# A change to a kernel

A Trainium2 kernel in Tile. Each change is traced through the code before it is run; then its result is given, and at the end why.

## The inputs

From the reference program:

~~~python
D_MODEL = 1024
BATCH = 1
SEQ = 512
DEPTH = 2
EPS = 1e-6
D_FF = 2816
CONV_WIDTH = 4
D_RG = D_MODEL // 2
RG_BLOCKS = 8
RG_C = 8.0
ML_HEADS = 4
D_ML = D_MODEL // 2
ML_HEAD_DIM = D_ML // ML_HEADS
ML_CHUNK = 128
D_AB_IN = 2 * D_RG + 4 * D_ML + 2 * ML_HEADS
NSA_HEADS = 16
NSA_GROUPS = 4
NSA_HEAD_DIM = 64
NSA_KV = NSA_GROUPS * NSA_HEAD_DIM
NSA_WIDTH = NSA_HEADS * NSA_HEAD_DIM
CMP_BLOCK = 32
CMP_STRIDE = 16
CMP_HIDDEN = 256
SEL_BLOCK = 64
SEL_TOPN = 8
WINDOW = 256
NSA_QBLOCK = 64
NSA_BRANCHES = 3
D_NSA_IN = NSA_WIDTH + 6 * NSA_KV + NSA_BRANCHES * NSA_HEADS
FORCED_SCORE = 1e6
N_EVEN = (DEPTH + 1) // 2
N_ODD = DEPTH // 2
kernel_name = "hybrid_rglru_mlstm_nsa_macaron"
~~~

The reference program's inputs, by name, type and shape:

~~~text
x: float32 [1, 512, 1024]
ffn1_norm: float32 [2, 1024]
ffn1_w_gu: float32 [2, 1024, 5632]
ffn1_w_down: float32 [2, 2816, 1024]
mix_norm: float32 [2, 1024]
ffn2_norm: float32 [2, 1024]
ffn2_w_gu: float32 [2, 1024, 5632]
ffn2_w_down: float32 [2, 2816, 1024]
ab_w_in: float32 [1, 1024, 3080]
rg_conv_w: float32 [1, 4, 512]
rg_conv_b: float32 [1, 512]
rg_w_r: float32 [1, 8, 64, 64]
rg_b_r: float32 [1, 512]
rg_w_i: float32 [1, 8, 64, 64]
rg_b_i: float32 [1, 512]
rg_lambda: float32 [1, 512]
ml_conv_w: float32 [1, 4, 1024]
ml_conv_b: float32 [1, 1024]
ml_b_i: float32 [1, 4]
ml_b_f: float32 [1, 4]
ml_norm: float32 [1, 512]
ab_w_out: float32 [1, 1024, 1024]
nsa_w_in: float32 [1, 1024, 2608]
nsa_pe_k: float32 [1, 32, 64]
nsa_k_w1: float32 [1, 2048, 256]
nsa_k_b1: float32 [1, 256]
nsa_k_w2: float32 [1, 256, 64]
nsa_pe_v: float32 [1, 32, 64]
nsa_v_w1: float32 [1, 2048, 256]
nsa_v_b1: float32 [1, 256]
nsa_v_w2: float32 [1, 256, 64]
nsa_b_gate: float32 [1, 48]
nsa_w_out: float32 [1, 1024, 1024]
final_norm: float32 [1024]
~~~

## The kernel

This version passes the check below. Parts that the changes do not touch are left out, as marked.

~~~python
import math
from contextlib import ExitStack
import concourse.bass as bass
import concourse.tile as tile
from concourse import mybir
F32 = mybir.dt.float32
F32R = mybir.dt.float32r
AF = mybir.ActivationFunctionType
OP = mybir.AluOpType
P = 128
T = 512
NT = T // P
D = 1024
KT = D // P
DFF = 2816
JT = DFF // P
EPS = 1e-6
BIG = 1e30
CW = 1024
BW = 4 * 516
RAWB = 2
AHEAD = 60
PSB = 4
NCMP = 31
PRM = {}
def _prm_columns():
    n = 0
    for name, w in (
        ("ffn1_norm0", 8), ("ffn1_norm1", 8), ("mix_norm0", 8), ("mix_norm1", 8),
        ("ffn2_norm0", 8), ("ffn2_norm1", 8), ("final_norm", 8),
        ("rg_conv_w", 16), ("rg_conv_b", 4), ("rg_b_r", 4), ("rg_b_i", 4), ("rg_lambda", 4),
        ("ml_conv_w", 32), ("ml_conv_b", 8), ("ml_norm", 4), ("ml_b_i", 1), ("ml_b_f", 1),
        ("k_b1", 2), ("v_b1", 2), ("pe_k", 16), ("pe_v", 16), ("b_gate", 1),
    ):
        PRM[name] = n
        n += w
    return n
NPRM = _prm_columns()
def build(tc, a, out, stages=("f0a", "ab", "f0b", "f1a", "nsa", "f1b")):
    nc = tc.nc
    with ExitStack() as ctx:
        cp = ctx.enter_context(tc.tile_pool(name="cp", bufs=1))
        bp = ctx.enter_context(tc.tile_pool(name="bp", bufs=1))
        wp = ctx.enter_context(tc.tile_pool(name="wp", bufs=3))
        tp = ctx.enter_context(tc.tile_pool(name="tp", bufs=2))
        pp = ctx.enter_context(tc.tile_pool(name="pp", bufs=8, space=bass.MemoryType.PSUM))
        X = [cp.tile([P, T], F32, name=f"X{i}", tag=f"X{i}") for i in range(KT)]
        prm = cp.tile([P, NPRM], F32, name="prm")
        ones = cp.tile([P, 2], F32, name="ones")
        ident = cp.tile([P, P], F32, name="ident")
        acc = cp.tile([P, T], F32, name="acc")
        R = cp.tile([P, T], F32, name="R")
        Rcol = cp.tile([P, NT], F32, name="Rcol")
        def blk(i, dt, name):
            return bp.tile([P, BW], dt, name=name, tag=f"b{i}")
        def slots(blocks, dt, name):
            return [t[:, s * T:(s + 1) * T] for t in (blk(b, dt, f"{name}{b}") for b in blocks) for s in range(4)]
        def col(name, i=0, rows=P):
            c = PRM[name] + i
            return prm[:rows, c:c + 1]
        def psum():
            return pp.tile([P, T], F32, name="ps", bufs=PSB)
        def psum3():
            return pp.tile([P, T], F32, name="pf", bufs=1)
        def psum2():
            return pp.tile([P, T], F32, name="pt", bufs=7 - PSB)
        nc.sync.dma_start(prm, a["prm"])
        nc.vector.memset(ones, 1.0)
        nc.gpsimd.memset(ident, 0.0)
        nc.gpsimd.affine_select(out=ident, in_=ident, compare_op=OP.not_equal, fill=1.0,
                                base=0, pattern=[[-1, P]], channel_multiplier=1)
        def operand(b):
            x = slots((b, b + 1, b + 2, b + 3), F32R, "x")
            return x[:8], x[8:]
        def prep(i, g, x, sq=True):
            gc = col(g, i)
            xh, xl = x[0][i], x[1][i]
            nc.scalar.activation(xh, X[i], AF.Copy, scale=gc)
            nc.vector.scalar_tensor_tensor(xl, X[i], gc, xh.bitcast(F32), op0=OP.mult, op1=OP.subtract)
            if sq:
                square(i)
        def square(i):
            if i == 0:
                nc.scalar.activation(acc, X[i], AF.Square)
            else:
                sq = tp.tile([P, T], F32, name="t2", bufs=3)
                nc.scalar.activation(sq, X[i], AF.Square)
                nc.gpsimd.tensor_add(acc, acc, sq)
        def rsqrt(dst, ms):
            t = tp.tile([P, 16], F32, name="rt")[:, :ms.shape[1]]
            nc.scalar.activation(t, ms, AF.Sqrt)
            nc.vector.reciprocal(dst, t)
            nc.vector.tensor_mul(t, dst, dst)
            nc.vector.tensor_mul(t, t, ms)
            nc.vector.tensor_scalar(t, t, -0.5, 1.5, op0=OP.mult, op1=OP.add)
            nc.vector.tensor_mul(dst, dst, t)
        def rms():
            ps = psum()
            for t in range(NT):
                nc.tensor.matmul(ps[:, 2 * t:2 * t + 2], acc[:, t * P:(t + 1) * P], ones, start=True, stop=True)
            ms = tp.tile([P, NT], F32, name="ms")
            nc.vector.tensor_scalar(ms, ps[:, 0:2 * NT:2], 1.0 / D, EPS, op0=OP.mult, op1=OP.add)
            rsqrt(Rcol, ms)
            ps = psum()
            for t in range(NT):
                nc.tensor.matmul(ps[:, t * P:(t + 1) * P], Rcol[:, t:t + 1].to_broadcast([P, P]), ident,
                                 start=True, stop=True)
            nc.scalar.activation(R, ps, AF.Copy)
        def wraw(src, n=CW):
            raw = wp.tile([P, CW], F32, name="raw", bufs=RAWB)
            nc.sync.dma_start(raw[:, :n], src)
            return raw
        def wload(src, n=CW, eng=None):
            with tc.high_priority(offset=AHEAD):
                raw = wraw(src, n)
                hi = wp.tile([P, CW], F32R, name="whi")
                lo = wp.tile([P, CW], F32R, name="wlo")
                nc.scalar.activation(hi[:, :n], raw[:, :n], AF.Copy)
                (eng or nc.vector).tensor_sub(lo[:, :n], raw[:, :n], hi[:, :n].bitcast(F32))
            return hi, lo
        def mm3(ps, wh, wl, xh, xl, start, stop):
            nc.tensor.matmul(ps, wh, xh, start=start, stop=False)
            nc.tensor.matmul(ps, wh, xl, start=False, stop=False)
            nc.tensor.matmul(ps, wl, xh, start=False, stop=stop)
        def proj(src, x, eng=None, ps=None):
            hi, lo = wload(src, eng=eng)
            ps = ps or psum()
            for k in range(KT):
                mm3(ps, hi[:, k * P:(k + 1) * P], lo[:, k * P:(k + 1) * P], x[0][k], x[1][k],
                    k == 0, k == KT - 1)
            return ps
        early = {}
        def ahead(x, name, ids):
            for i in ids:
                early[name, i] = proj(a[name][i], x)
            rms()
        def fm(x, name, i, eng=None, ps=None):
            return early.pop((name, i), None) or proj(a[name][i], x, eng, ps)
        def proj_tok(src, x):
            pss = [psum() for _ in range(NT)]
            for c in range(KT // 2):
                hi, lo = wload(src[c])
                for kk in range(2):
                    k = 2 * c + kk
                    wh, wl = hi[:, kk * T:(kk + 1) * T], lo[:, kk * T:(kk + 1) * T]
                    for t in range(NT):
                        xh = x[0][k][:, t * P:(t + 1) * P]
                        xl = x[1][k][:, t * P:(t + 1) * P]
                        nc.tensor.matmul(pss[t], xh, wh, start=k == 0, stop=False)
                        nc.tensor.matmul(pss[t], xl, wh, start=False, stop=False)
                        nc.tensor.matmul(pss[t], xh, wl, start=False, stop=k == KT - 1)
            return pss
        def ffn(wgu, wd, x, hb, nxt):
            hs = slots(hb, F32R, "h")
            HH, HL = hs[0::2], hs[1::2]
            for j in range(JT):
                gh, gl = wload(wgu[j, 0])
                uh, ul = wload(wgu[j, 1])
                pg, pu = psum(), psum2()
                seq = [(k, w) for k in range(KT) for w in range(2)]
                if j:
                    seq.sort(key=lambda e: e[1])
                for k, w in seq:
                    ks = slice(k * P, (k + 1) * P)
                    ps, hi, lo = ((pg, gh, gl), (pu, uh, ul))[w]
                    mm3(ps, hi[:, ks], lo[:, ks], x[0][k], x[1][k], k == 0, k == KT - 1)
                if j == 0:
                    rms()
                t1 = tp.tile([P, T], F32, name="t1", bufs=3)
                t2 = tp.tile([P, T], F32, name="t2", bufs=3)
# ... lines 171 to 174 left out
                hh, hl = HH[j], HL[j]
                nc.scalar.activation(hh, t2, AF.Copy)
                nc.vector.tensor_sub(hl, t2, hh.bitcast(F32))
            for i in range(KT):
                ps = psum()
                for c0 in range(0, JT, 8):
                    n = min(8, JT - c0)
                    hi, lo = wload(wd[i, :, c0 * P:(c0 + n) * P], n * P)
                    for k in range(n):
                        kk = c0 + k
                        mm3(ps, hi[:, k * P:(k + 1) * P], lo[:, k * P:(k + 1) * P], HH[kk], HL[kk],
                            kk == 0, kk == JT - 1)
                nc.vector.scalar_tensor_tensor(X[i], ps, 0.5, X[i], op0=OP.mult, op1=OP.add)
                nxt(i)
        def out_proj(w, yh, yl, nxt, lead):
            for i0, n in ((0, lead), *((i, 1) for i in range(lead, KT))):
                ts = [(i, *wload(w[i]), psum()) for i in range(i0, i0 + n)]
                for half in range(2):
                    for _, hi, lo, ps in ts:
                        for k in range(4 * half, 4 * half + 4):
                            mm3(ps, hi[:, k * P:(k + 1) * P], lo[:, k * P:(k + 1) * P], yh[k], yl[k],
                                k == 0, k == KT - 1)
                for i, _, _, ps in ts:
                    nc.vector.tensor_add(X[i], ps, X[i])
                    nxt(i)
        def ab(x, nxt):
            NH = 4
# ... lines 202 to 208 left out
            EP, KQ = slots((15,), F32, "ep"), slots((16,), F32, "kq")
# ... lines 210 to 212 left out
            C = misc[:, :NH * 129].rearrange("p (h e) -> p h e", h=NH)
            h4 = lambda s: s.rearrange("p (h t) -> p h t", h=NH)
            mask = cp.tile([P, P], F32, name="mlmask")
# ... lines 216 to 219 left out
            sp = cp.tile([P, 4], F32, name="sp")
            w1 = cp.tile([P, 4], F32, name="spw1")
            w2 = cp.tile([P, 4], F32, name="spw2")
            w3 = cp.tile([P, 4], F32, name="spw3")
# ... lines 224 to 237 left out
            nc.vector.tensor_scalar(sp, w3, 4.0, None, op0=OP.mult)
            def conv(ps, w, i, n, b, dst, y):
                nc.vector.tensor_mul(y, ps, R)
                nc.scalar.activation(dst, y, AF.Identity, scale=col(w, 3 * n + i), bias=col(b, i))
                for s in range(1, 4):
                    nc.vector.scalar_tensor_tensor(dst[:, s:], y[:, :T - s], col(w, (3 - s) * n + i), dst[:, s:],
                                                   op0=OP.mult, op1=OP.add)
            wg = NUM.rearrange("p c h e -> p (c h e)")[:, :8 * P]
            nc.sync.dma_start(wg, a["rg_gates"])
            def rg_conv(i):
                ps = fm(x, "ab_fm", i)
                y = tp.tile([P, T], F32, name="t2", bufs=3)
                conv(ps, "rg_conv_w", i, 4, "rg_conv_b", rg[i % 2][0], y)
            def rg_scan(i):
                y = tp.tile([P, T], F32, name="t2", bufs=3)
# ... lines 253 to 266 left out
            M, LI, Z, E_ = (misc[q:q + 4, 516:516 + T] for q in (0, 32, 64, 96))
            G, LF, Bc = (misc[q:q + 4, 516 + T:516 + 2 * T] for q in (0, 32, 64))
            EM = misc[0:4, 516 + 2 * T:516 + 3 * T]
            O4 = ones[0:4, 0:1].to_broadcast([4, T])
            gcol = cp.tile([P, NT, 8], F32, name="gcol")
# ... lines 272 to 290 left out
            def gate_cols():
                ps = psum2()
                for c in range(NT):
                    cs = slice(c * P, (c + 1) * P)
                    nc.tensor.transpose(ps[:, c * 8:c * 8 + 4], G[:, cs], ident[:4, :4])
                    nc.tensor.transpose(ps[:, c * 8 + 4:c * 8 + 8], EM[:, cs], ident[:4, :4])
                nc.vector.tensor_copy(gcol, ps[:, :NT * 8])
            def qk(i):
                ps = fm(x, "ab_fm", 5 + i, nc.gpsimd)
                y = tp.tile([P, T], F32, name="t2", bufs=3)
                dst = qT[:, i] if i < 4 else kT[:, i - 4]
                conv(ps, "ml_conv_w", i, 8, "ml_conv_b", dst, y)
                nc.scalar.activation(dst, dst, AF.Silu)
            def out_gate(i):
                ps = fm(x, "ab_fm", 13 + i, nc.gpsimd)
                z = tp.tile([P, T], F32, name="t1", bufs=3)
                nc.vector.tensor_mul(z, ps, R)
                nc.scalar.activation(z, z, AF.Sigmoid)
                nc.vector.tensor_scalar(sig_o[:, i], z, col("ml_norm", i), None, op0=OP.mult)
            def rg_out(i):
                ps = fm(x, "ab_fm", 17 + i, nc.gpsimd)
                z = tp.tile([P, T], F32, name="t1", bufs=3)
                nc.vector.tensor_mul(z, ps, R)
                nc.scalar.activation(z, z, AF.Gelu_apprx_tanh)
                nc.vector.tensor_mul(z, z, hs[i])
                nc.scalar.activation(yah[i], z, AF.Copy)
                nc.vector.tensor_sub(yal[i], z, yah[i].bitcast(F32))
# ... lines 318 to 331 left out
            SC = 128 ** -0.5
            mlast = None
            for c in range(NT):
# ... lines 335 to 342 left out
                mlast = tp.tile([P, NH], F32, name="mlast")
                nc.vector.tensor_copy(mlast, h4(pm)[:, :, P - 1])
                if c:
                    Dt = h4(tp.tile([P, T], F32, name="t2", bufs=3))
# ... lines 347 to 375 left out
            YB = [blk(b, F32R, n)[:, :4 * T].rearrange("p (h t) -> p h t", h=NH) for b, n in ((6, "ybh"), (7, "ybl"))]
            n16 = lambda name: cp.tile([P, NT, NH], F32, name=name)
# ... lines 378 to 392 left out
            for c in range(NT):
# ... lines 394 to 398 left out
                z = h4(tp.tile([P, T], F32, name="t2", bufs=3))
# ... lines 400 to 404 left out
        def nsa(x, nxt):
# ... lines 406 to 408 left out
            KH = slots((4,), F32R, "kh")
            b5, b6, b7 = (blk(b, F32R, f"k{b}") for b in (5, 6, 7))
            KL = [b5[:, m * T:(m + 1) * T] for m in range(2)]
            VC = b5[:, 2 * T:3 * T].rearrange("p (g e) -> p g e", g=NG)
            kw = [t[:, n * 576:(n + 1) * 576] for t in (b6, b7) for n in range(3)]
            KWH, KWL = kw[0:4], kw[4:6]
            V = [t[:, n * 1024:(n + 1) * 1024].rearrange("p (b g e) -> p b g e", b=2, g=NG)
                 for t in (blk(b, F32R, f"v{b}") for b in (8, 9)) for n in range(2)]
            PB = [blk(b, F32, f"pb{b}") for b in (14, 15, 16)]
            TT = [t[:, :5 * 256].rearrange("p (g t) -> p g t", g=5) for t in PB[:2]]
            HID = PB[2][:, 0:4 * 124]
# ... lines 420 to 422 left out
            MC = PB[1][:, 1792:1920].rearrange("p (t n) -> p t n", t=NT)
            PC = [t.rearrange("p (r n) -> p r n", r=2)
                  for t in (PB[1][:, 1920:1984], PB[1][:, 1984:2048], PB[2][:, 1792:1856], PB[2][:, 1856:1920])]
            MS = cp.tile([P, T], F32, name="MS")
            MW = cp.tile([P, 3 * P], F32, name="MW")
            valid0 = cp.tile([P, 2], F32, name="valid0")
# ... lines 429 to 434 left out
            nc.gpsimd.affine_select(out=MW[:, 2 * P:], in_=MW[:, 2 * P:], compare_op=OP.is_ge, fill=BIG,
                                    base=0, pattern=[[-1, P]], channel_multiplier=1)
            nc.gpsimd.memset(MC, 0.0)
            nc.gpsimd.affine_select(out=MC, in_=MC, compare_op=OP.is_ge, fill=BIG,
                                    base=-31, pattern=[[P, NT], [-16, 32]], channel_multiplier=1)
            nc.gpsimd.memset(valid0, 1.0)
            nc.gpsimd.affine_select(out=valid0, in_=valid0, compare_op=OP.is_ge, fill=0.0,
                                    base=-31, pattern=[[0, 2]], channel_multiplier=1)
            nc.sync.dma_start(w2, a["cmp_w2"])
            def cmp_in(kv, m):
                tt = TT[kv]
                ps = fm(x, "nsa_fm", 2 * kv + m)
                for gg in range(2):
                    g, rr = 2 * m + gg, half[gg]
                    nc.vector.tensor_mul(tt[top, g], ps[rr, 0::2], R[rr, 0::2])
                    nc.vector.tensor_mul(tt[bot, g], ps[rr, 1::2], R[rr, 1::2])
            hid = {}
            def cmp_hidden(kv, w1, pe, b1):
                tt = TT[kv]
                nc.gpsimd.memset(tt[:, 4], 0.0)
                nc.gpsimd.tensor_copy(tt[:, 4, 0:16], prm[:, PRM[pe]:PRM[pe] + 16])
                p2 = [psum2(), psum2()]
                for c in range(4):
                    w = wraw(a[w1][c])
                    for q in range(4):
                        n = 4 * c + q
                        for m in range(2):
                            nc.tensor.matmul(p2[m][:, :155].rearrange("p (g n) -> p g n", g=5),
                                             w[:, q * 256 + m * P:q * 256 + (m + 1) * P],
                                             tt[:, :, n:n + 8 * 30 + 1:8], start=n == 0, stop=n == 15)
                    yield
                hid[kv] = []
                for m in range(2):
                    bb = tp.tile([P, 1], F32, name="cb")
                    nc.vector.tensor_add(bb, p2[m][:, 124:125], col(b1, m))
                    ht = HID[:, (2 * kv + m) * 124:(2 * kv + m + 1) * 124]
                    nc.scalar.activation(ht, p2[m][:, :124], AF.Gelu_apprx_tanh, bias=bb)
                    hid[kv].append(ht)
                yield
            def cmp_keys(hid):
                for K in kw:
                    for c0 in (31, 575):
                        nc.scalar.activation(K[:, c0:c0 + 1], MS[:, 0:1], AF.Copy)
                ps = psum2()
                for m in range(2):
                    nc.tensor.matmul(ps[:, :124], w2[:, m * P:(m + 1) * P], hid[m], start=m == 0, stop=m == 1)
                for g in range(NG):
                    rr = half[g % 2]
                    kc = ps[:, g * NCMP:(g + 1) * NCMP]
                    for c0 in (0, 544):
                        d = slice(c0, c0 + NCMP)
                        nc.scalar.activation(KWH[g][:, d], kc, AF.Copy)
                        nc.vector.tensor_sub(KWL[g // 2][rr, d], kc[rr], KWH[g][rr, d].bitcast(F32))
            def cmp_values(hid):
                nc.scalar.activation(VC[0:32], MS[0:32].rearrange("p (g e) -> p g e", g=NG), AF.Copy, scale=0.0)
                ps = psum2()
                for g in range(NG):
                    for m in range(2):
                        nc.tensor.matmul(ps[:NCMP, g * H2:(g + 1) * H2], hid[m][:, g * NCMP:(g + 1) * NCMP],
                                         w2[:, 2 * P + m * H2:2 * P + (m + 1) * H2], start=m == 0, stop=m == 1)
                vc = ps[:NCMP, :256].rearrange("p (g e) -> p g e", g=NG)
                nc.scalar.activation(VC[:NCMP, :, 0:H2], vc, AF.Copy)
                nc.vector.tensor_sub(VC[:NCMP, :, H2:P], vc, VC[:NCMP, :, 0:H2].bitcast(F32))
            def keys(br, m):
                ps = fm(x, "nsa_fm", 4 + 2 * br + m, nc.gpsimd if m else None, psum3() if m else None)
                y = tp.tile([P, T], F32, name="t1", bufs=3)
                nc.vector.tensor_mul(y, ps, R)
                kl = KL[m] if br == 0 else KWL[m][:, 32:544]
                for gg in range(2):
                    g, own, oth = 2 * m + gg, half[gg], half[1 - gg]
                    kh = KH[g] if br == 0 else KWH[g][:, 32:544]
                    nc.scalar.activation(kh[own], y[own], AF.Copy)
                    nc.scalar.activation(kh[oth], y[own], AF.Copy)
                    nc.vector.tensor_sub(kl[own], y[own], kh[own].bitcast(F32))
            def values():
                pss = proj_tok(a["nsa_v"], x)
                for t in range(NT):
                    pv = pss[t].rearrange("p (b g e) -> p b g e", b=2, g=NG)
                    nc.scalar.activation(V[t][:, :, :, 0:H2], pv, AF.Copy, scale=Rcol[:, t:t + 1])
                    nc.vector.scalar_tensor_tensor(V[t][:, :, :, H2:P], pv, Rcol[:, t:t + 1],
                                                   V[t][:, :, :, 0:H2].bitcast(F32), op0=OP.mult, op1=OP.subtract)
            def gates():
                ps = proj(a["nsa_fm"][8], x)
                gz = tp.tile([P, T], F32, name="t1", bufs=3)
                nc.vector.tensor_mul(gz[:48], ps[:48], R[:48])
                nc.scalar.activation(gz[:48], gz[:48], AF.Sigmoid, bias=col("b_gate", rows=48))
                ps = psum2()
                for t in range(NT):
                    nc.tensor.transpose(ps[:, t * 48:(t + 1) * 48], gz[:48, t * P:(t + 1) * P], ident[:48, :48])
                nc.vector.tensor_copy(gate, ps[:, :NT * 48].rearrange("p (t c) -> p t c", t=NT))
            QH = {}
            def queries(m):
                g = m // 2
                if m % 2 == 0:
                    QH[g] = slots((10 + g % 2,), F32R, "q")
                ps = fm(x, "nsa_fm", 9 + m, nc.gpsimd if m > 1 else None, psum3())
                y = tp.tile([P, T], F32, name="t1", bufs=3)
                nc.vector.scalar_tensor_tensor(y, ps, -0.125, R, op0=OP.mult, op1=OP.mult)
                for par in range(2):
                    q = QH[g][2 * (m % 2) + par]
                    own, oth = half[par], half[1 - par]
                    nc.scalar.activation(q[own], y[own], AF.Copy)
                    if par == g % 2:
                        nc.vector.tensor_sub(q[oth], y[own], q[own].bitcast(F32))
                    else:
                        nc.scalar.activation(q[oth], y[own], AF.Copy)
                        nc.vector.tensor_sub(q[own], y[own], q[own].bitcast(F32))
            OB = {}
            cnt = [0, 0, 0]
            def room(n):
                b, at = cnt[1], cnt[2]
                if at + n > ring[b].shape[1]:
                    b, at = (b + 1) % len(ring), 0
                cnt[1:] = b, at + n
                return ring[b][:, at:at + n]
            def attend(g, qb, par):
                qs = slice(qb * P, (qb + 1) * P)
                rr = half[g % 2]
                nk = (qb + 1) * P
                nw = min(3, qb + 1) * P
                w0, wwin, wcmp = (160, 0, 384) if qb == 3 else (0, 32, 0)
                n1, n2 = max(256, nk), max(256, nw + 32)
                mx = tp.tile([P, 2, 3], F32, name="mx", bufs=4)
                sm = tp.tile([P, 2, 3], F32, name="sm", bufs=4)
                cf = tp.tile([P, 2, 3], F32, name="cf", bufs=4)
                pc = PC[cnt[0] % len(PC)]
                pt = []
                for r in range(2):
                    q = QH[g][2 * r + par]
                    Pb = room(nk + nw)
                    p1, p2 = psum(), psum()
                    nc.tensor.matmul(p1[:, :n1], q[:, qs], KH[g][:, :n1], start=True, stop=False)
                    nc.tensor.matmul(p1[:, :n1], q[rr, qs], KL[g // 2][rr, :n1], start=False, stop=True)
                    nc.tensor.matmul(p2[:, :n2], q[:, qs], KWH[g][:, w0:w0 + n2], start=True, stop=False)
                    nc.tensor.matmul(p2[:, :n2], q[rr, qs], KWL[g // 2][rr, w0:w0 + n2], start=False, stop=True)
                    pslc, pw = Pb[:, 0:nk], Pb[:, nk:nk + nw]
                    for b, dst, src, msk in ((0, pc[:, r], p2[:, wcmp:wcmp + 32], MC[:, qb]),
                                             (1, pslc, p1[:, :nk], MS[:, T - nk:]),
                                             (2, pw, p2[:, wwin:wwin + nw], MW[:, 3 * P - nw:])):
                        nc.vector.tensor_tensor_reduce(out=dst, in0=src, in1=msk, scale=1.0, scalar=3e38,
                                                       op0=OP.add, op1=OP.min, accum_out=mx[:, r, b:b + 1])
                        nc.scalar.activation(dst, dst, AF.Exp, scale=-1.0, bias=mx[:, r, b:b + 1],
                                             accum_out=sm[:, r, b:b + 1])
                    pt.append((pc[:, r], pslc, pw))
                cnt[0] += 1
                gt = gate[:, qb, 12 * g:12 * g + 12].rearrange("p (r s b) -> p r s b", s=2, b=3)[:, :, par]
                nc.vector.reciprocal(cf, sm)
                nc.vector.tensor_mul(cf, cf, gt)
                if qb == 0:
                    nc.vector.tensor_mul(cf[:, :, 0], cf[:, :, 0], valid0)
                for b in (1, 2):
                    for r in range(2):
                        w = pt[r][b].shape[1]
                        nc.gpsimd.tensor_mul(pt[r][b], pt[r][b], cf[:, r, b:b + 1].to_broadcast([P, w]))
                nc.gpsimd.tensor_mul(pc, pc, cf[:, :, 0:1].to_broadcast([P, 2, 32]))
                po = psum2()
                kb0 = max(0, qb - 2)
                blocks = [(1, V[k][:, 0, g], k * P) for k in range(qb + 1)]
                blocks += [(2, V[k][:, 1, g], (k - kb0) * P) for k in range(kb0, qb + 1)]
                pairs = [blocks[n:n + 2] for n in range(0, len(blocks), 2)] + [[(0, VC[0:32, g], 0)]]
                for n, pair in enumerate(pairs):
                    kk = 32 if pair[0][0] == 0 else P
                    w = len(pair) * 2 * P
                    px = psum2()
                    for m, (b, _, off) in enumerate(pair):
                        for r in range(2):
                            nc.tensor.transpose(px[:kk, (2 * m + r) * P:(2 * m + r + 1) * P],
                                                pt[r][b][:, off:off + kk], ident)
                    ph = tp.tile([P, T], F32, name="t1", bufs=3).bitcast(F32R)
                    pl = tp.tile([P, T], F32, name="t2", bufs=3).bitcast(F32R)
                    nc.scalar.activation(ph[:kk, :w], px[:kk, :w], AF.Copy)
                    nc.vector.tensor_sub(pl[:kk, :w], px[:kk, :w], ph[:kk, :w].bitcast(F32))
                    for m, (_, v, _) in enumerate(pair):
                        ms = slice(m * 2 * P, (m + 1) * 2 * P)
                        nc.tensor.matmul(po[:, :2 * P], v, ph[:kk, ms], start=n == 0 and m == 0, stop=False)
                        nc.tensor.matmul(po[:, :2 * P], v, pl[:kk, ms], start=False,
                                         stop=n == len(pairs) - 1 and m == len(pair) - 1)
                if g not in OB:
                    OB[g] = blk((12, 13, 0, 1)[g], F32R, f"o{g}")[:, :4 * T].rearrange("p (k t) -> p k t", k=4)
                o = tp.tile([P, T], F32, name="t2", bufs=3)[:H2, :2 * P]
                nc.scalar.activation(o, po[H2:, :2 * P], AF.Copy)
                nc.vector.tensor_add(o, po[:H2, :2 * P], o)
                oh, ol = OB[g][half[par], 0:2, qs], OB[g][half[par], 2:4, qs]
                o = o.rearrange("p (k t) -> p k t", k=2)
                nc.vector.tensor_copy(oh, o)
                nc.vector.tensor_sub(ol, o, oh.bitcast(F32))
            def out_half(m, nxt):
                for i in range(KT):
                    hi, lo = wload(a["nsa_out"][i][:, m * 4 * P:(m + 1) * 4 * P], 4 * P)
                    ps = psum() if m else psum3()
                    for k in range(4):
                        ob = OB[2 * m + k // 2]
                        mm3(ps, hi[:, k * P:(k + 1) * P], lo[:, k * P:(k + 1) * P], ob[:, k % 2], ob[:, 2 + k % 2],
                            k == 0, k == 3)
                    nc.vector.tensor_add(X[i], ps, X[i])
                    if nxt:
                        nxt(i)
            ahead(x, "nsa_fm", (0, 1, 2))
            for kv in range(2):
                for m in range(2):
                    cmp_in(kv, m)
            hk, hv = cmp_hidden(0, "k_w1", "pe_k", "k_b1"), cmp_hidden(1, "v_w1", "pe_v", "v_b1")
            for f in (lambda: keys(0, 0), lambda: keys(1, 0), values, lambda: queries(0)):
                next(hk)
                f()
            next(hk)
            for f in (lambda: cmp_keys(hid[0]), lambda: queries(1), gates):
                next(hv)
                f()
            next(hv)
            next(hv)
            cmp_values(hid[1])
            fill = {0: [lambda: queries(2), lambda: queries(3), lambda: keys(0, 1), lambda: keys(1, 1)],
                    1: [lambda: queries(4), lambda: queries(5), lambda: queries(6), lambda: queries(7)],
                    2: [], 3: [lambda: out_half(0, None)]}
            ring += [wp.tile([P, CW], F32, name="seg", tag=t) for t in ("whi", "wlo")]
            for g in range(NG):
                if g == 2:
                    ring[3:] = []
                    cnt[1:] = 0, 0
                    ring += [blk(b, F32, f"pb{b}")[:, 0:1792] for b in (2, 3)]
                for qb in range(NT):
                    for par in range(2):
                        attend(g, qb, par)
                for f in fill[g]:
                    f()
            out_half(1, nxt)
        plan = {"f0a": "ffn1_norm0", "ab": "mix_norm0", "f0b": "ffn2_norm0",
                "f1a": "ffn1_norm1", "nsa": "mix_norm1", "f1b": "ffn2_norm1"}
        stages = list(stages)
        base = 0
        x = operand(base)
        for i in range(KT):
            nc.sync.dma_start(X[i], a["xT"][:, i])
            prep(i, plan[stages[0]], x, False)
        for i in range(KT):
            square(i)
        for n, st in enumerate(stages):
            nbase = 4 if st == "nsa" else base
            xn = []
            def nxt(i, n=n, nbase=nbase, xn=xn):
                if n + 1 == len(stages):
                    square(i)
                else:
                    if not xn:
                        xn.append(operand(nbase))
                    prep(i, plan[stages[n + 1]], xn[0])
            if st == "ab":
                ab(x, nxt)
            elif st == "nsa":
                nsa(x, nxt)
            else:
                f = {"f0a": 0, "f0b": 1, "f1a": 2, "f1b": 3}[st]
                hb = list(range(4, 15)) if base == 0 else list(range(4)) + list(range(8, 15))
                ffn(a["wgu"][f], a["wd"][f], x, hb, nxt)
            base = nbase
            x = xn[0] if xn else None
        rms()
        for i in range(KT):
            y = tp.tile([P, T], F32, name="t1", bufs=3)
            nc.vector.scalar_tensor_tensor(y, X[i], col("final_norm", i), R, op0=OP.mult, op1=OP.mult)
            nc.sync.dma_start(out[:, i], y)
def layout(inputs):
# ... lines 698 to 700 left out
    r = {}
    r["xT"] = v["x"][0].T.reshape(KT, P, T).transpose(1, 0, 2)
    def mtiles(w):
        k, m = w.shape
        return w.reshape(k // P, P, m // P, P).transpose(2, 1, 0, 3).reshape(m // P, P, k)
    def padded(w):
        z = np.zeros((w.shape[0], P), f)
        z[:, :w.shape[1]] = w
        return z
    gus, wds = [], []
    for n in range(2):
        for nm in ("ffn1", "ffn2"):
            gus.append(mtiles(v[nm + "_w_gu"][n]).reshape(2, JT, P, D).transpose(1, 0, 2, 3))
            wds.append(mtiles(v[nm + "_w_down"][n]))
    r["wgu"], r["wd"] = np.stack(gus), np.stack(wds)
    w = v["ab_w_in"][0]
# ... lines 717 to 719 left out
    r["ab_fm"] = np.concatenate([mtiles(w[:, 0:512]), mtiles(wif), mtiles(w[:, 1024:2048]),
                                 mtiles(w[:, 2560:3072]), mtiles(w[:, 512:1024])])
    tok = lambda w: w.reshape(4, 2, P, T).transpose(0, 2, 1, 3).reshape(4, P, 2 * T)
    r["ab_v"] = tok(w[:, 2048:2560])
    r["ab_out"] = mtiles(v["ab_w_out"][0])
# ... lines 725 to 731 left out
    r["nsa_fm"] = np.concatenate([mtiles(w[:, 1024:1280]), mtiles(w[:, 1280:1536]), mtiles(w[:, 1536:1792]),
                                  mtiles(w[:, 2048:2304]), mtiles(padded(w[:, 2560:2608])), mtiles(w[:, 0:1024])])
# ... lines 734 to 741 left out
    def put(name, cols):
        cols = np.asarray(cols)
        prm[:cols.shape[0], PRM[name]:PRM[name] + cols.shape[1]] = cols
# ... lines 745 to 761 left out
def kernel(**inputs):
# ... lines 763 to 767 left out
    aps = {n: nc.dram_tensor(n, x.shape, mybir.dt.from_np(x.dtype), kind="ExternalInput").ap()
           for n, x in arrays.items()}
    out = nc.dram_tensor("out_0_dram", (P, KT, T), F32, kind="ExternalOutput").ap()
# ... lines 771 to 775 left out
~~~

## The check

Each version is built for the chip and then run in the instruction-level simulator with its race detector on. The run must end, and the outputs must be finite and agree with the reference within bounds. A version can fail by a data race, a semaphore race, a deadlock, NaN or inf, wrong values, a read of memory that it has not written, or a refusal by the build. The simulator fills memory that was never written with NaN and refuses most reads of bytes that still belong to an earlier tile. Tile gives a tile its slot at its first write; tiles of one tag take their slots in the order in which the code first writes them, while other ready work may be reordered; a deadlock over slots is found when the kernel is built.

## Change 1, to the kernel above

~~~diff
--- before.py
+++ after.py
@@ -20,7 +20,7 @@
 BW = 4 * 516
 RAWB = 2
 AHEAD = 60
-PSB = 4
+PSB = 5
 NCMP = 31
 PRM = {}
 def _prm_columns():
@@ -61,9 +61,9 @@
         def psum():
             return pp.tile([P, T], F32, name="ps", bufs=PSB)
         def psum3():
-            return pp.tile([P, T], F32, name="pf", bufs=1)
+            return pp.tile([P, T], F32, name="ps", bufs=PSB)
         def psum2():
-            return pp.tile([P, T], F32, name="pt", bufs=7 - PSB)
+            return pp.tile([P, T], F32, name="pt", bufs=8 - PSB)
         nc.sync.dma_start(prm, a["prm"])
         nc.vector.memset(ones, 1.0)
         nc.gpsimd.memset(ident, 0.0)
@@ -134,6 +134,16 @@
             for i in ids:
                 early[name, i] = proj(a[name][i], x)
             rms()
+        def proj_steps(src, x, eng, done):
+            hi, lo = wload(src, eng=eng)
+            ps = psum()
+            for k in range(KT):
+                mm3(ps, hi[:, k * P:(k + 1) * P], lo[:, k * P:(k + 1) * P], x[0][k], x[1][k],
+                    k == 0, k == KT - 1)
+                if k < KT - 1:
+                    yield
+            done(ps)
+            yield
         def fm(x, name, i, eng=None, ps=None):
             return early.pop((name, i), None) or proj(a[name][i], x, eng, ps)
         def proj_tok(src, x):
@@ -495,8 +505,8 @@
                 vc = ps[:NCMP, :256].rearrange("p (g e) -> p g e", g=NG)
                 nc.scalar.activation(VC[:NCMP, :, 0:H2], vc, AF.Copy)
                 nc.vector.tensor_sub(VC[:NCMP, :, H2:P], vc, VC[:NCMP, :, 0:H2].bitcast(F32))
-            def keys(br, m):
-                ps = fm(x, "nsa_fm", 4 + 2 * br + m, nc.gpsimd if m else None, psum3() if m else None)
+            def keys(br, m, ps=None):
+                ps = ps or proj(a["nsa_fm"][4 + 2 * br + m], x)
                 y = tp.tile([P, T], F32, name="t1", bufs=3)
                 nc.vector.tensor_mul(y, ps, R)
                 kl = KL[m] if br == 0 else KWL[m][:, 32:544]
@@ -523,11 +533,11 @@
                     nc.tensor.transpose(ps[:, t * 48:(t + 1) * 48], gz[:48, t * P:(t + 1) * P], ident[:48, :48])
                 nc.vector.tensor_copy(gate, ps[:, :NT * 48].rearrange("p (t c) -> p t c", t=NT))
             QH = {}
-            def queries(m):
+            def queries(m, ps=None):
+                ps = ps or proj(a["nsa_fm"][9 + m], x)
                 g = m // 2
                 if m % 2 == 0:
                     QH[g] = slots((10 + g % 2,), F32R, "q")
-                ps = fm(x, "nsa_fm", 9 + m, nc.gpsimd if m > 1 else None, psum3())
                 y = tp.tile([P, T], F32, name="t1", bufs=3)
                 nc.vector.scalar_tensor_tensor(y, ps, -0.125, R, op0=OP.mult, op1=OP.mult)
                 for par in range(2):
@@ -547,7 +557,8 @@
                     b, at = (b + 1) % len(ring), 0
                 cnt[1:] = b, at + n
                 return ring[b][:, at:at + n]
-            def attend(g, qb, par):
+            def scores(u):
+                g, qb, par = u
                 qs = slice(qb * P, (qb + 1) * P)
                 rr = half[g % 2]
                 nk = (qb + 1) * P
@@ -558,6 +569,7 @@
                 sm = tp.tile([P, 2, 3], F32, name="sm", bufs=4)
                 cf = tp.tile([P, 2, 3], F32, name="cf", bufs=4)
                 pc = PC[cnt[0] % len(PC)]
+                cnt[0] += 1
                 pt = []
                 for r in range(2):
                     q = QH[g][2 * r + par]
@@ -568,18 +580,19 @@
                     nc.tensor.matmul(p2[:, :n2], q[:, qs], KWH[g][:, w0:w0 + n2], start=True, stop=False)
                     nc.tensor.matmul(p2[:, :n2], q[rr, qs], KWL[g // 2][rr, w0:w0 + n2], start=False, stop=True)
                     pslc, pw = Pb[:, 0:nk], Pb[:, nk:nk + nw]
-                    for b, dst, src, msk in ((0, pc[:, r], p2[:, wcmp:wcmp + 32], MC[:, qb]),
-                                             (1, pslc, p1[:, :nk], MS[:, T - nk:]),
-                                             (2, pw, p2[:, wwin:wwin + nw], MW[:, 3 * P - nw:])):
+                    for b, dst, src, msk in ((1, pslc, p1[:, :nk], MS[:, T - nk:]),
+                                             (2, pw, p2[:, wwin:wwin + nw], MW[:, 3 * P - nw:]),
+                                             (0, pc[:, r], p2[:, wcmp:wcmp + 32], MC[:, qb])):
                         nc.vector.tensor_tensor_reduce(out=dst, in0=src, in1=msk, scale=1.0, scalar=3e38,
                                                        op0=OP.add, op1=OP.min, accum_out=mx[:, r, b:b + 1])
                         nc.scalar.activation(dst, dst, AF.Exp, scale=-1.0, bias=mx[:, r, b:b + 1],
                                              accum_out=sm[:, r, b:b + 1])
                     pt.append((pc[:, r], pslc, pw))
-                cnt[0] += 1
-                gt = gate[:, qb, 12 * g:12 * g + 12].rearrange("p (r s b) -> p r s b", s=2, b=3)[:, :, par]
+                    if r == 0:
+                        yield
                 nc.vector.reciprocal(cf, sm)
-                nc.vector.tensor_mul(cf, cf, gt)
+                nc.vector.tensor_mul(cf, cf, gate[:, qb, 12 * g:12 * g + 12]
+                                     .rearrange("p (r s b) -> p r s b", s=2, b=3)[:, :, par])
                 if qb == 0:
                     nc.vector.tensor_mul(cf[:, :, 0], cf[:, :, 0], valid0)
                 for b in (1, 2):
@@ -587,12 +600,18 @@
                         w = pt[r][b].shape[1]
                         nc.gpsimd.tensor_mul(pt[r][b], pt[r][b], cf[:, r, b:b + 1].to_broadcast([P, w]))
                 nc.gpsimd.tensor_mul(pc, pc, cf[:, :, 0:1].to_broadcast([P, 2, 32]))
-                po = psum2()
+                probs[u] = pt
+                yield
+            def outputs(u):
+                g, qb, par = u
+                qs = slice(qb * P, (qb + 1) * P)
+                pt = probs.pop(u)
                 kb0 = max(0, qb - 2)
                 blocks = [(1, V[k][:, 0, g], k * P) for k in range(qb + 1)]
                 blocks += [(2, V[k][:, 1, g], (k - kb0) * P) for k in range(kb0, qb + 1)]
                 pairs = [blocks[n:n + 2] for n in range(0, len(blocks), 2)] + [[(0, VC[0:32, g], 0)]]
-                for n, pair in enumerate(pairs):
+                parts = []
+                def turn(pair):
                     kk = 32 if pair[0][0] == 0 else P
                     w = len(pair) * 2 * P
                     px = psum2()
@@ -604,35 +623,47 @@
                     pl = tp.tile([P, T], F32, name="t2", bufs=3).bitcast(F32R)
                     nc.scalar.activation(ph[:kk, :w], px[:kk, :w], AF.Copy)
                     nc.vector.tensor_sub(pl[:kk, :w], px[:kk, :w], ph[:kk, :w].bitcast(F32))
-                    for m, (_, v, _) in enumerate(pair):
+                    parts.append((kk, ph, pl))
+                po = []
+                def add(n):
+                    kk, ph, pl = parts[n]
+                    for m, (_, v, _) in enumerate(pairs[n]):
                         ms = slice(m * 2 * P, (m + 1) * 2 * P)
-                        nc.tensor.matmul(po[:, :2 * P], v, ph[:kk, ms], start=n == 0 and m == 0, stop=False)
-                        nc.tensor.matmul(po[:, :2 * P], v, pl[:kk, ms], start=False,
-                                         stop=n == len(pairs) - 1 and m == len(pair) - 1)
+                        nc.tensor.matmul(po[0][:, :2 * P], v, ph[:kk, ms], start=n == 0 and m == 0, stop=False)
+                        nc.tensor.matmul(po[0][:, :2 * P], v, pl[:kk, ms], start=False,
+                                         stop=n == len(pairs) - 1 and m == len(pairs[n]) - 1)
+                for n, pair in enumerate(pairs):
+                    turn(pair)
+                    yield
+                    if n == 0:
+                        po.append(psum2())
+                    else:
+                        add(n - 1)
+                        yield
+                add(len(pairs) - 1)
                 if g not in OB:
                     OB[g] = blk((12, 13, 0, 1)[g], F32R, f"o{g}")[:, :4 * T].rearrange("p (k t) -> p k t", k=4)
                 o = tp.tile([P, T], F32, name="t2", bufs=3)[:H2, :2 * P]
-                nc.scalar.activation(o, po[H2:, :2 * P], AF.Copy)
-                nc.vector.tensor_add(o, po[:H2, :2 * P], o)
+                nc.scalar.activation(o, po[0][H2:, :2 * P], AF.Copy)
+                nc.vector.tensor_add(o, po[0][:H2, :2 * P], o)
                 oh, ol = OB[g][half[par], 0:2, qs], OB[g][half[par], 2:4, qs]
                 o = o.rearrange("p (k t) -> p k t", k=2)
                 nc.vector.tensor_copy(oh, o)
                 nc.vector.tensor_sub(ol, o, oh.bitcast(F32))
-            def out_half(m, nxt):
+                yield
+            probs = {}
+            def out_half(m, nxt, ps=psum):
                 for i in range(KT):
                     hi, lo = wload(a["nsa_out"][i][:, m * 4 * P:(m + 1) * 4 * P], 4 * P)
-                    ps = psum() if m else psum3()
+                    acc_ = ps()
                     for k in range(4):
                         ob = OB[2 * m + k // 2]
-                        mm3(ps, hi[:, k * P:(k + 1) * P], lo[:, k * P:(k + 1) * P], ob[:, k % 2], ob[:, 2 + k % 2],
+                        mm3(acc_, hi[:, k * P:(k + 1) * P], lo[:, k * P:(k + 1) * P], ob[:, k % 2], ob[:, 2 + k % 2],
                             k == 0, k == 3)
-                    nc.vector.tensor_add(X[i], ps, X[i])
+                        yield
+                    nc.vector.tensor_add(X[i], acc_, X[i])
                     if nxt:
                         nxt(i)
-            ahead(x, "nsa_fm", (0, 1, 2))
-            for kv in range(2):
-                for m in range(2):
-                    cmp_in(kv, m)
             hk, hv = cmp_hidden(0, "k_w1", "pe_k", "k_b1"), cmp_hidden(1, "v_w1", "pe_v", "v_b1")
             for f in (lambda: keys(0, 0), lambda: keys(1, 0), values, lambda: queries(0)):
                 next(hk)
@@ -644,21 +675,52 @@
             next(hv)
             next(hv)
             cmp_values(hid[1])
-            fill = {0: [lambda: queries(2), lambda: queries(3), lambda: keys(0, 1), lambda: keys(1, 1)],
-                    1: [lambda: queries(4), lambda: queries(5), lambda: queries(6), lambda: queries(7)],
-                    2: [], 3: [lambda: out_half(0, None)]}
-            ring += [wp.tile([P, CW], F32, name="seg", tag=t) for t in ("whi", "wlo")]
-            for g in range(NG):
-                if g == 2:
-                    ring[3:] = []
-                    cnt[1:] = 0, 0
-                    ring += [blk(b, F32, f"pb{b}")[:, 0:1792] for b in (2, 3)]
-                for qb in range(NT):
-                    for par in range(2):
-                        attend(g, qb, par)
-                for f in fill[g]:
-                    f()
-            out_half(1, nxt)
+            def fillers():
+                for f, n, m in ((queries, 11, 2), (queries, 12, 3), (keys, 5, (0, 1)), (keys, 7, (1, 1)),
+                                (queries, 13, 4), (queries, 14, 5), (queries, 15, 6), (queries, 16, 7)):
+                    m = m if isinstance(m, tuple) else (m,)
+                    yield from proj_steps(a["nsa_fm"][n], x, nc.gpsimd, lambda ps, f=f, m=m: f(*m, ps))
+            units = [(g, qb, par) for g in range(NG) for qb in range(NT) for par in range(2)]
+            work, more = fillers(), out_half(0, None)
+            left = [64, 32]
+            def fill(n):
+                for _ in range(n):
+                    if left[0]:
+                        left[0] -= 1
+                        next(work)
+                    elif left[1] and stage[0] >= 2:
+                        left[1] -= 1
+                        next(more)
+            stage = [0]
+            LEAD = 2
+            with tc.manual_schedule(engines={mybir.EngineType.PE}):
+                for u in units[:LEAD]:
+                    for _ in scores(u):
+                        fill(2)
+                for n, u in enumerate(units):
+                    stage[0] = u[0]
+                    if n == 16:
+                        assert not left[0]
+                        ring += [blk(b, F32, f"pb{b}")[:, 0:1792] for b in (2, 3)]
+                    sc = scores(units[n + LEAD]) if n + LEAD < len(units) else iter(())
+                    ou = outputs(u)
+                    quota = -(-left[0] // (15 - n)) if left[0] else -(-left[1] // (32 - n))
+                    pieces = 2 * (u[1] + 1) + 2
+                    done = 0
+                    for k, _ in enumerate(ou):
+                        if k in (0, 2):
+                            next(sc, None)
+                        want = min(quota, -(-quota * (k + 1) // pieces))
+                        fill(want - done)
+                        done = max(done, want)
+                    for _ in sc:
+                        pass
+                    fill(quota - done)
+                fill(100)
+            for _ in more:
+                pass
+            for _ in out_half(1, nxt):
+                pass
         plan = {"f0a": "ffn1_norm0", "ab": "mix_norm0", "f0b": "ffn2_norm0",
                 "f1a": "ffn1_norm1", "nsa": "mix_norm1", "f1b": "ffn2_norm1"}
         stages = list(stages)
~~~

### Trace

**Step 1. The hunks.**
- `PSB` goes from 4 to 5: tag "ps" has 5 slots.
- `psum3` now draws from tag "ps". Tag "pt" has `8 - PSB` = 3 slots. Tag "pf" is gone.
- New generator `proj_steps`: `wload`, one "ps" tile, eight `mm3`, then `done(ps)`.
- `keys` and `queries` take an optional `ps`, otherwise they call `proj`. `QH[g]` is created after the projection.
- `attend` is split into `scores` and `outputs`. `cnt[0] += 1` moves up, the branch order becomes 1, 2, 0, and `probs[u]` carries the results.
- `outputs`: `turn(n)` runs one pair ahead of `add(n - 1)`, and `po` is requested after the first `turn`. Tags touched: "pt", "t1", "t2".
- `out_half` becomes a generator.
- Removed: `ahead(x, "nsa_fm", (0, 1, 2))` and the loop calling `cmp_in(kv, m)`.
- The driver is replaced by an interleaved one under `tc.manual_schedule`. The two "seg" ring entries and the `ring[3:] = []` reset are removed.

**Step 2. PSUM space.** Each tile is [128, 512] fp32, 2 KiB per partition, one bank. The Trainium skill, page "PSUM — Partial Sum Buffer", gives 8 banks per partition. Before: 4 + 1 + 3 = 8. After: 5 + 3 = 8, which fits.

**Step 3. Who writes `TT` now?** `TT = [t[:, :5 * 256].rearrange("p (g t) -> p g t", g=5) for t in PB[:2]]`, where `PB` are fresh tiles "pb14", "pb15", "pb16" of tags b14, b15, b16, created inside `nsa`. `TT[0]` is columns 0..1279 of `PB[0]`, groups g = 0..4 of 256 columns each.

The writers in the passing version:
- `cmp_in`: `tt[top, g]` and `tt[bot, g]` for `g = 2 * m + gg`, so g = 0..3, columns 0..1023.
- `cmp_hidden`: `nc.gpsimd.memset(tt[:, 4], 0.0)` and the copy into `tt[:, 4, 0:16]`, columns 1024..1279 only.

The only calls to `cmp_in` were in the removed loop. The added driver calls `scores`, `outputs`, `fill`, `proj_steps` and `out_half`. `fillers` uses `nsa_fm` indices 11, 12, 5, 7, 13, 14, 15, 16, none of 0..3. `cmp_in` stays defined and is never called, so columns 0..1023 of `PB[0]` and `PB[1]` have no writer before `cmp_hidden`.

**Step 4. The first read of `TT`.** The first `next(hk)` runs `cmp_hidden(0, ...)` to its first `yield`. With c = 0, q = 0, n = 0, m = 0, the matmul's moving operand is `tt[:, :, n:n + 8 * 30 + 1:8]`: all five groups, columns 0, 8, ..., 240 of each. That is 31 per group, and 5 × 31 = 155, matching `p2[m][:, :155]`. Groups 0..3 give 124 elements per partition that this tile never wrote.

Does the tile have a slot, so that the build gets this far? The memset of `tt[:, 4]` is a write to `PB[0]`, so it receives slot b14 at that point at the latest.

What do the bytes hold? The stage before `nsa` is "f1a", run with `base == 0`, so `hb = list(range(4, 15))`. That is 11 blocks × 4 = 44 slots, and `HH, HL = hs[0::2], hs[1::2]` for JT = 22. Block 14 is tile "h14", slots 40..43, which are `HH[20]`, `HL[20]`, `HH[21]`, `HL[21]` at columns 0..2047. Columns 0..1023 of b14 therefore still belong to "h14". The simulator refuses such a read, and the read does not depend on the schedule.

**Step 5. Could the left-out lines supply the write?** Lines 406–408, 420–422 and 429–434 of `nsa` are left out, and the diff leaves them unchanged. They precede the definition of `cmp_in`, so they cannot call it. The printed code shows `cmp_in` as the writer of groups 0..3, and the finding rests on that.

**Step 6. What else went with `ahead`?** `ahead` ends in `rms()`, the writer of `R` and `Rcol`. With it removed, `keys`, `queries`, `gates` and `values` read the `R` and `Rcol` from `rms()` at `j == 0` of stage "f1a", computed for X before that FFN's update. Those bytes are written under their own names, so the read is legal but the scale is wrong. This is a wrong-values fault that only shows at the final comparison, after step 4. `early` receives no "nsa_fm" entries, and `keys` and `queries` no longer look there, so no tile is left held.

**Step 7. Does tracing the driver raise?** `work` yields 8 times per projection (7 inside the loop, 1 after `done`), 8 × 8 = 64 = `left[0]`. The lead-in runs 2 units × 2 yields × `fill(2)` = 8, which completes `queries(2)` and leaves 56.
- n = 0..10: quota = ceil(56/15) = 4, and it stays 4 down to ceil(16/5) = 4 at n = 10, leaving 12.
- n = 11..14: 12/4 = 3, 9/3 = 3, 3, 3, leaving 0.
- n = 15: `left[0]` is 0, so the division by `15 - n` is skipped. The assert at n = 16 holds.

In n = 15 `stage[0]` is 1, so `fill` does nothing. `more` yields 8 × 4 = 32 = `left[1]`, and the trailing loop finishes its last add. `OB[0]` and `OB[1]` exist after n = 0 and n = 8, before `more` starts at n = 16. The counts close.

**Step 8. Fillers against their consumers.** Steps done after unit n ≤ 10 are 8 + 4(n + 1).
- `scores(units[8])`, g = 1, starts in n = 6. It needs `queries(2)`, `queries(3)`, `keys(0, 1)`, `keys(1, 1)`, finished at step 32, the end of n = 5. In time.
- `queries(4)` finishes at step 40, the end of n = 7, and rewrites b10. The last g = 0 scores, `units[7]`, were traced in n = 5. In time.
- `queries(6)` finishes at step 56. After n = 10 the count is 52, after n = 11 it is 55, so step 56 falls in n = 12. It creates `QH[3]` on tag b11, which `QH[1]` holds. `scores(units[15])`, g = 1, is traced in n = 13 and still reads `QH[1]`.

Is that a cycle? The first write of the new tile is the ScalarE copy, which waits for the release of `QH[1]`. That release needs PE matmuls traced later. With PE held to trace order, PE work in between needs ScalarE copies and "ps", "t1" and "t2" slots. ScalarE and VectorE are not named in `manual_schedule`, so ready work may pass the waiting copy. The waiting group holds one "t1" slot (`y`), since `ps` is released once `y` is written. `outputs` holds at most two "t1" slots at once (`ph` of pairs n − 1 and n), and 1 + 2 = 3 = `bufs`. It fits, so a build deadlock does not follow, though it is not ruled out.

**Step 9. Slots inside `outputs`.** "pt": `px` is released after the copy and subtraction into `ph` and `pl`, and `po` takes its slot at `add(0)`. One `po` plus up to two `px` is 3. "t2": two `pl`, then `o`, is 3. "ps": one filler plus `p1`, `p2` per `r`, within 5. `PC` has 4 entries against 3 units in flight. These close.

**Step 10. The ring.** The initial `ring` is left out. With three units in flight each taking up to 2 × 896 columns, `room` could reuse a region before `outputs` reads it. That would be ordered by trace and give wrong values, later than step 4.

**Step 11. Forecast.** Ranked by what is met first: a build-time deadlock from step 8 would come earliest, but the slot count leaves a way through. The read in step 4 is certain on every schedule: the first `cmp_hidden` matmul reads `TT[0]` groups 0..3, bytes still belonging to "h14", before any attention work. NaN and the wrong `R` of step 6 would come after it. The expected failure is the refused read.

Verdict before the run: it reads memory that it has not written, or goes out of bounds (chance of passing: 1 in 100).

### Result

The version read memory that it had not written, or went out of bounds.

~~~text
RuntimeError: Attempt to read data for sbuf tensor pb14_8654 (id: 1025) accessed memory that's potentially conflicting with
  - h14_6357 (line 55, 
~~~

## Trying a fix

Steps 3 and 4 found this: "pb14_8654" is `PB[0]`, whose groups 0 to 3 lost their writer `cmp_in`, and "h14_6357" is the earlier tile. The message is cut after "(line 55, ". The repair must restore that writer and the `rms()` of step 6.

~~~diff
--- before.py
+++ after.py
@@ -665,4 +665,8 @@
                     if nxt:
                         nxt(i)
+            ahead(x, "nsa_fm", (0, 1, 2))
+            for kv in range(2):
+                for m in range(2):
+                    cmp_in(kv, m)
             hk, hv = cmp_hidden(0, "k_w1", "pe_k", "k_b1"), cmp_hidden(1, "v_w1", "pe_v", "v_b1")
             for f in (lambda: keys(0, 0), lambda: keys(1, 0), values, lambda: queries(0)):
~~~

The four `cmp_in` calls write groups 0 to 3 of both `TT`, and `rms()` renews `R` and `Rcol`. The three early tiles and one of `rms()` fit in five "ps" slots. The new interleaved driver is now reached: its "t1" count closes at exactly three, and a likely three-block ring holds three units in flight. A deadlock over slots or an overwritten ring region remains the risk, but the counts favour a pass. Chance of passing: 80 in 100.

The patched version passed the check.

The pass confirms that the restored calls supply the missing bytes and that the interleaved driver builds and agrees with the reference. It did not test the `cmp_in` loop and `ahead` apart, and the patched version was not run on a chip. The patch cures the fault and gives up nothing of the new driver. By the code, a bare `rms()` before the loop should also serve, since `fm` falls back to `proj`; that version was not run. The three-block ring in the forecast guesses at left-out lines.

## Why change 1 failed

The rule comes from the check: most reads of bytes that still belong to an earlier tile are refused, and the read by this matmul is one of them. A partial write gives the new tile its slot, but it does not supply the columns that it leaves out. Before the change, the four `cmp_in` calls wrote those columns ahead of the first `next(hk)`.

By the code, a chip would be harmed too: the matmul would multiply leftover FFN activations, giving wrong compressed keys (not run).

The trace in hindsight. Step 4 decided it, on step 3's search for writers. One claim in step 8 is false: `scores(units[8])`, with g = 1, does not need `keys(0, 1)` and `keys(1, 1)`. By `g = 2 * m + gg` these write the keys of groups 2 and 3, while group 1 reads keys written by `keys(0, 0)` and `keys(1, 0)`. The finding that the fillers come in time still holds.

Step 5 rested on left-out lines of `nsa`; the refusal shows that they do not cover what was read. Step 10 rested on the left-out initial `ring`.

The failing version reached the simulator, so step 8's possible build deadlock did not arise and step 7's counts held. The patched version keeps the same driver and the same `room`, and it passed, so step 10's overwrite of a live region did not show either. Step 6's stale `R` and `Rcol` were never seen in a run of their own, since the refusal came first and `ahead` brings back `rms()`.

To carry over. When a rewrite of a stage's driver drops call lines, list each helper left without a caller and the bytes it wrote, then find the first read of those bytes. In a tile on a reused tag, a partial write such as one memset leaves the other columns holding the earlier tile's data.
